# A change to a kernel

A Trainium2 kernel in Tile. Each change is traced through the code before it is run; then its result is given, and at the end why.

## The inputs

From the reference program:

~~~python
D_MODEL = 1024
BATCH = 1
SEQ = 1024
DEPTH = 1
SSD_HEADS = 16
SSD_HEAD_DIM = 64
SSD_WIDTH = SSD_HEADS * SSD_HEAD_DIM
SSD_GROUPS = 2
SSD_STATE = 128
CONV_WIDTH = 4
CHUNK = 128
CONV_CH = SSD_WIDTH + 2 * SSD_GROUPS * SSD_STATE
ATT_HEADS = 16
ATT_HEAD_DIM = 64
ATT_WIDTH = ATT_HEADS * ATT_HEAD_DIM
Q_BLOCK = 128
MIX_WIDTH = SSD_WIDTH + ATT_WIDTH
IN_SIZES = (SSD_WIDTH, CONV_CH, SSD_HEADS, ATT_WIDTH, ATT_WIDTH, ATT_WIDTH, ATT_HEADS)
IN_WIDTH = sum(IN_SIZES)
D_FF = 4 * D_MODEL
EPS = 1e-5
kernel_name = "hymba_ssd_fox_sqrelu_block"
_first_inputs = setup_inputs
_narrow_inputs = setup_inputs
~~~

The reference program's inputs, by name, type and shape:

~~~text
x: float32 [1, 1024, 1024]
norm_mix_w: float32 [1, 1024]
w_in: float32 [1, 1024, 5664]
conv_w: float32 [1, 4, 1536]
conv_b: float32 [1, 1536]
dt_bias: float32 [1, 16]
a_log: float32 [1, 16]
d_skip: float32 [1, 16]
ssd_norm_w: float32 [1, 1024]
f_bias: float32 [1, 16]
w_out: float32 [1, 2048, 1024]
norm_mlp_w: float32 [1, 1024]
w_up: float32 [1, 1024, 4096]
w_down: float32 [1, 4096, 1024]
norm_final_w: float32 [1024]
~~~

## The kernel

This version passes the check below. Parts that the changes do not touch are left out, as marked.

~~~python
# ... lines 1 to 3 stand in the diff
from concourse import mybir
from concourse._compat import with_exitstack
from concourse.masks import make_identity
F32 = mybir.dt.float32
F32R = mybir.dt.float32r
BF16 = mybir.dt.bfloat16
AF = mybir.ActivationFunctionType
ALU = mybir.AluOpType
AX = mybir.AxisListType
P = 128
T = 1024
D = 1024
NK = D // P
NT = T // P
SSD_W = 1024
NH = 16
HD = 64
GW = 512
GH = 8
COL_Z = 0
COL_X = 1024
COL_B = 2048
COL_C = 2304
COL_DT = 2560
COL_Q = 2576
COL_K = 3600
COL_V = 4624
COL_F = 5648
FF = 4096
NF = FF // P
EPS = 1e-5
NEG = -1e30
@with_exitstack
def tile_hymba_block(
    ctx: ExitStack,
    tc: tile.TileContext,
    x: bass.AP,
    norm_mix_w: bass.AP,
    w_in: bass.AP,
    conv_w: bass.AP,
    conv_b: bass.AP,
    dt_bias: bass.AP,
    a_log: bass.AP,
    d_skip: bass.AP,
    ssd_norm_w: bass.AP,
    f_bias: bass.AP,
    w_out: bass.AP,
    norm_mlp_w: bass.AP,
    w_up: bass.AP,
    w_down: bass.AP,
    norm_final_w: bass.AP,
    out: bass.AP,
):
    nc = tc.nc
    xin = x[0]
    win = w_in[0]
    wout = w_out[0]
# ... lines 61 to 63 left out
    cp = ctx.enter_context(tc.tile_pool(name="cp", bufs=1))
    mp = ctx.enter_context(tc.tile_pool(name="mp", bufs=1))
    sp = ctx.enter_context(tc.tile_pool(name="sp", bufs=2))
    dp = ctx.enter_context(tc.tile_pool(name="dp", bufs=1, space=bass.MemoryType.DRAM))
    pp = ctx.enter_context(tc.tile_pool(name="pp", bufs=1, space=bass.MemoryType.PSUM))
    BUFS = {"hT": 16, "ws": 2, "w": 6, "q": 12, "v": 4, "p": 4, "p0": 4, "t": 6, "y": 2, "vt": 1}
    PBUFS = {"d": 2, "s": 3, "t": 2, "v": 1}
    def sb(tag, shape, dt, name):
        return mp.tile(shape, dt, name=name, tag=tag, bufs=BUFS[tag])
    def small(shape, tag, name, bufs=4):
        return sp.tile(shape, F32, name=name, tag=tag, bufs=bufs)
    def ps(tag, name):
        return pp.tile([P, 512], F32, name=name, tag=tag, bufs=PBUFS[tag])
    def r32(ap):
        return ap.bitcast(F32)
    ident = cp.tile([P, P], F32, name="ident")
    make_identity(nc, ident)
    identb = cp.tile([P, P], BF16, name="identb")
    nc.vector.tensor_copy(identb, ident)
    ones = sb("t", [P, P], F32, "ones")
    nc.vector.memset(ones, 1.0)
    mask01 = cp.tile([P, P], F32, name="mask01")
    nc.gpsimd.affine_select(
        out=mask01, in_=ones, pattern=[[1, P]], compare_op=ALU.is_ge,
        fill=0.0, base=0, channel_multiplier=-1,
# ... lines 89 to 92 left out
    nc.gpsimd.affine_select(
        out=maskf, in_=zero, pattern=[[-1, P]], compare_op=ALU.is_ge,
        fill=NEG, base=0, channel_multiplier=1,
    )
    maskb = cp.tile([P, P], BF16, name="maskb")
# ... lines 98 to 110 left out
    def conv_wt(j, ct):
        return prm[:, j * 12 + ct:j * 12 + ct + 1]
    def conv_bs(ct):
        return prm[:, 48 + ct:49 + ct]
    def mixw(k):
        return prm[:, 60 + k:61 + k]
    def ssdw(k):
        return prm[:, 68 + k:69 + k]
    def mlpw(k):
        return prm[:, 76 + k:77 + k]
    dskip = cp.tile([P, NH], F32, name="dskip")
# ... lines 122 to 140 left out
    def wload(src, name):
        ws = sb("ws", [P, NK, P], F32, f"ws_{name}")
        if not isinstance(src, (list, tuple)):
            src = [(src, 0, P)]
        for s, a, b in src:
            nc.sync.dma_start(out=ws[:, :, a:b], in_=s)
        return ws
    def wsplit(ws, name, th="w", tl="w"):
        wh = sb(th, list(ws.shape), F32R, f"wh_{name}")
        wl = sb(tl, list(ws.shape), F32R, f"wl_{name}")
        nc.gpsimd.tensor_scalar(out=wh, in0=ws, scalar1=1.0, scalar2=1.0, op0=ALU.mult, op1=ALU.mult)
        nc.vector.tensor_tensor(out=wl, in0=ws, in1=r32(wh), op=ALU.subtract)
        return wh, wl
    def wcols(w, c0, n=P):
        return w[:, c0:c0 + n].rearrange("(k p) c -> p k c", p=P)
    def norm_transpose(src_tiles, wt, hh, hl, th, name):
        for k in range(NK):
            pt = ps(("s", "t")[k % 2], f"nt_{name}_{th}_{k}")
# ... lines 159 to 162 left out
            dh = hh[k][:, th * 512:(th + 1) * 512]
            dl = hl[k][:, th * 512:(th + 1) * 512]
# ... lines 165 to 168 left out
    hh = [sb("hT", [P, T], F32R, f"hh{k}") for k in range(NK)]
    hl = [sb("hT", [P, T], F32R, f"hl{k}") for k in range(NK)]
    for th in range(2):
        xs_t = []
        for ti in range(4):
            tt = th * 4 + ti
            xt = sb("q", [P, D], F32, f"x{tt}")
            nc.sync.dma_start(out=xt, in_=xin[tt * P:(tt + 1) * P, :])
            sq = sb("p", [P, D], F32, f"xsq{tt}")
            ss = small([P, 1], "ss1", f"ss_x{tt}")
            nc.scalar.activation(sq, xt, AF.Square, accum_out=ss)
            rs = rstd_of(ss, D, f"x{tt}")
# ... lines 181 to 183 left out
    def proj_T(wh, wl, name, m=P):
        res = []
        for th in range(2):
            pd = ps("d", f"pj_{name}_{th}")
            n = 0
            for k in range(NK):
                for a, b in ((wh, hh), (wh, hl), (wl, hh)):
                    nc.tensor.matmul(
                        pd[:m], a[:, k, :], b[k][:, th * 512:(th + 1) * 512],
                        start=(n == 0), stop=(n == 3 * NK - 1),
                    )
                    n += 1
            res.append(pd)
            yield th, pd
    wdt = sb("p0", [P, NK, 32], F32, "wdt")
    nc.sync.dma_start(out=wdt[:, :, 0:16], in_=wcols(win, COL_DT, 16))
    nc.sync.dma_start(out=wdt[:, :, 16:32], in_=wcols(win, COL_F, 16))
    wdh = sb("p0", [P, NK, 32], F32R, "wdh")
    nc.gpsimd.tensor_scalar(out=wdh, in0=wdt, scalar1=1.0, scalar2=1.0, op0=ALU.mult, op1=ALU.mult)
    wdl = sb("p0", [P, NK, 32], F32R, "wdl")
    nc.vector.tensor_tensor(out=wdl, in0=wdt, in1=r32(wdh), op=ALU.subtract)
    raw_t = sb("q", [32, T], F32, "g_raw")
    for th, pd in proj_T(wdh, wdl, "dtf", 32):
        nc.scalar.copy(raw_t[:, th * 512:(th + 1) * 512], pd[:32])
    def gates():
        g3 = [P, NT, 32]
        pt = ps("t", "g_tr")
# ... lines 211 to 215 left out
        v_t = sb("p0", g3, F32, "g_v")
        nc.vector.tensor_tensor(out=v_t, in0=pt3, in1=row(hbias), op=ALU.add)
        nc.vector.tensor_tensor(out=v_t, in0=v_t, in1=row(hsgn), op=ALU.mult)
        e_t = sb("p0", g3, F32, "g_e")
        nc.vector.scalar_tensor_tensor(out=e_t, in0=v_t, scalar=-1.0, in1=v_t, op0=ALU.mult, op1=ALU.max)
        nc.scalar.activation(e_t, e_t, AF.Exp, scale=-1.0)
        s_t = sb("p0", g3, F32, "g_s")
        nc.vector.tensor_scalar_add(s_t, e_t, 2.0)
        nc.vector.reciprocal(s_t, s_t)
        nc.vector.tensor_tensor(out=s_t, in0=s_t, in1=e_t, op=ALU.mult)
        s2_t = sb("p0", g3, F32, "g_s2")
        nc.vector.tensor_tensor(out=s2_t, in0=s_t, in1=s_t, op=ALU.mult)
        l_t = e_t
        nc.vector.tensor_scalar_mul(l_t, s2_t, 2.0 / 15.0)
        for m in (13, 11, 9, 7, 5, 3):
            nc.vector.scalar_tensor_tensor(
                out=l_t, in0=l_t, scalar=2.0 / m, in1=s2_t, op0=ALU.add, op1=ALU.mult
            )
        nc.vector.scalar_tensor_tensor(out=l_t, in0=l_t, scalar=2.0, in1=s_t, op0=ALU.add, op1=ALU.mult)
        nc.vector.scalar_tensor_tensor(out=s_t, in0=v_t, scalar=0.0, in1=l_t, op0=ALU.max, op1=ALU.add)
        nc.vector.tensor_tensor(out=v_t, in0=s_t, in1=row(hdec), op=ALU.mult)
        sp_t = cp.tile([P, NT, NH], F32, name="g_sp")
        nc.vector.tensor_copy(sp_t, s_t[:, :, 0:NH])
        a_t = sb("q", [32, T], F32, "g_a")
        for hf in range(2):
            pa = ps("t", f"g_at{hf}")
            for c in range(4):
                nc.tensor.transpose(pa[0:32, c * P:(c + 1) * P], v_t[:, hf * 4 + c, :], ident)
            nc.scalar.copy(a_t[:, hf * 512:(hf + 1) * 512], pa[0:32])
        return sp_t, a_t
    sp_t, a_t = gates()
    on_t = sb("q", [32, T], F32, "g_on")
    nc.vector.memset(on_t, 1.0)
    c_t = sb("q", [32, T], F32, "g_c")
    nc.vector.tensor_tensor_scan(
        out=c_t, data0=on_t, data1=a_t, initial=0.0, op0=ALU.mult, op1=ALU.add
    )
    nc.vector.memset(on_t.rearrange("h (c l) -> h c l", l=P)[:, :, 0:1], 0.0)
    cum_t = sb("q", [32, T], F32, "g_cum")
    nc.vector.tensor_tensor_scan(
        out=cum_t, data0=on_t, data1=a_t, initial=0.0, op0=ALU.mult, op1=ALU.add
    )
    cum_d = dp.tile([16, T], F32, name="cum_d")
    nc.sync.dma_start(out=cum_d, in_=cum_t[0:16])
    cq_d = dp.tile([16, 4, T], F32, name="cq_d")
    ck_d = dp.tile([16, 4, T], F32, name="ck_d")
    c1 = sb("q", [32, T], F32R, "g_c1")
    nc.vector.tensor_copy(c1, c_t)
    c2 = sb("q", [32, T], F32R, "g_c2")
    nc.vector.tensor_tensor(out=c2, in0=c_t, in1=r32(c1), op=ALU.subtract)
    onr = sb("q", [32, T], F32R, "g_onr")
    nc.vector.tensor_scalar(out=onr, in0=c_t, scalar1=0.0, scalar2=1.0, op0=ALU.mult, op1=ALU.add)
    nc.sync.dma_start(out=cq_d[:, 0, :], in_=r32(c1[16:32]))
    nc.sync.dma_start(out=cq_d[:, 1, :], in_=r32(onr[16:32]))
    nc.sync.dma_start(out=cq_d[:, 2, :], in_=r32(c2[16:32]))
    nc.sync.dma_start(out=cq_d[:, 3, :], in_=r32(onr[16:32]))
    n1 = sb("q", [32, T], F32R, "g_n1")
    nc.vector.tensor_scalar_mul(n1, r32(c1), -1.0)
    n2 = sb("q", [32, T], F32R, "g_n2")
    nc.vector.tensor_scalar_mul(n2, r32(c2), -1.0)
    nc.sync.dma_start(out=ck_d[:, 0, :], in_=r32(onr[16:32]))
    nc.sync.dma_start(out=ck_d[:, 1, :], in_=r32(n1[16:32]))
    nc.sync.dma_start(out=ck_d[:, 2, :], in_=r32(onr[16:32]))
    nc.sync.dma_start(out=ck_d[:, 3, :], in_=r32(n2[16:32]))
    ce_d = dp.tile([16, NT], F32, name="ce_d")
    nc.sync.dma_start(
        out=ce_d, in_=cum_t[0:16].rearrange("h (c l) -> h c l", l=P)[:, :, P - 1]
    )
    cdb = cp.tile([P, NH, NT], F32, name="cdb")
    nc.sync.dma_start(
        out=cdb.rearrange("p h c -> p (h c)"),
        in_=ce_d.rearrange("h c -> (h c)").partition_broadcast(P),
    )
    pt = ps("t", "tq_cum")
    for c in range(NT):
        nc.tensor.transpose(pt[:, c * 32:(c + 1) * 32], cum_t[:, c * P:(c + 1) * P], ident[0:32, 0:32])
    tq = {"dt": sp_t}
    for nm in ("cum", "ecum", "dec"):
        tq[nm] = cp.tile([P, NT, NH], F32, name=f"tq_{nm}")
    nc.vector.tensor_copy(tq["cum"], pt[:, 0:256].rearrange("p (c h) -> p c h", h=32)[:, :, 0:NH])
    nc.scalar.activation(tq["ecum"], tq["cum"], AF.Exp)
    nc.vector.tensor_tensor(
        out=tq["dec"], in0=cdb.rearrange("p h c -> p c h"), in1=tq["cum"], op=ALU.subtract
    )
# ... lines 300 to 354 stand in the diff
                    wh, wl = whs[k // 4]
# ... lines 356 to 423 stand in the diff
                else:
                    nc.gpsimd.tensor_tensor(
                        out=nxt.rearrange("p (h d) -> p h d", d=HD),
                        in0=prev.rearrange("p (h d) -> p h d", d=HD),
# ... lines 428 to 622 stand in the diff
        nts = []
        for ti in range(4):
            tt = th * 4 + ti
            nt = sb("p", [P, D], F32, f"hn{tt}")
            ss = small([P, 1], "ss1", f"ss_m{tt}")
            nc.scalar.activation(nt, h1[tt], AF.Square, accum_out=ss)
            rs = rstd_of(ss, D, f"m{tt}")
            nc.vector.tensor_scalar_mul(nt, h1[tt], rs)
            nts.append(nt)
        norm_transpose(nts, mlpw, gh, gl, th, "m")
    wfb = sb("ws", [P, D], F32, "wfb")
    nc.sync.dma_start(out=wfb, in_=norm_final_w.partition_broadcast(P))
    FC = 2
    def mlp_up(c):
        us = []
        for f in range(FC):
            ff = c * FC + f
            ws = wload(wcols(wup, ff * P), f"up{ff}")
            wh, wl = wsplit(ws, f"up{ff}")
            row = []
            for th in range(2):
                pd = ps("d", f"pu{ff}_{th}")
                n = 0
                for k in range(NK):
                    for a, b in ((wh, gh), (wh, gl), (wl, gh)):
                        nc.tensor.matmul(
                            pd, a[:, k, :], b[k][:, th * 512:(th + 1) * 512],
                            start=(n == 0), stop=(n == 3 * NK - 1),
                        )
                        n += 1
                u = sb("t", [P, 512], F32, f"u{ff}_{th}")
                nc.scalar.activation(u, pd, AF.Relu)
                nc.gpsimd.tensor_tensor(out=u, in0=u, in1=u, op=ALU.mult)
                uu = sb("hT" if th == 0 else "p", [P, 2, 512], F32R, f"uu{ff}_{th}")
                nc.scalar.copy(uu[:, 0, :], u)
                nc.vector.tensor_tensor(out=uu[:, 1, :], in0=u, in1=r32(uu[:, 0, :]), op=ALU.subtract)
                row.append(uu)
            us.append(row)
        return us
    def mlp_wd(c):
        wd = []
        for f in range(FC):
            ff = c * FC + f
            ws = sb("ws", [P, D], F32, f"wsd{ff}")
            nc.sync.dma_start(out=ws, in_=wdown[ff * P:(ff + 1) * P, :])
            tg = "w" if c == NCH - 1 else "hT"
            wd.append(wsplit(ws, f"dn{ff}", th=tg, tl=tg))
        return wd
    def mlp_down(c, us, wd):
        for tt in range(NT):
            for dh in range(2):
                pd = ps("s", f"pn{c}_{tt}_{dh}")
                n = 0
                for f in range(FC):
                    a = us[f][tt // 4]
                    wh, wl = wd[f]
                    sl = slice((tt % 4) * P, (tt % 4 + 1) * P)
                    for ui, w in ((0, wh), (0, wl), (1, wh)):
                        nc.tensor.matmul(
                            pd, a[:, ui, sl], w[:, dh * 512:(dh + 1) * 512],
# ... lines 683 to 685 left out
                dst = h1[tt][:, dh * 512:(dh + 1) * 512]
                nc.vector.tensor_tensor(out=dst, in0=dst, in1=pd, op=ALU.add)
    NCH = NF // FC
    us = mlp_up(0)
    for c in range(NCH):
        wd = mlp_wd(c)
        nxt = mlp_up(c + 1) if c + 1 < NCH else None
        mlp_down(c, us, wd)
        us = nxt
    for tt in range(NT):
        ss = small([P, 1], "ss1", f"ss_f{tt}")
        sq = sb("p", [P, D], F32, f"fsq{tt}")
        nc.scalar.activation(sq, h1[tt], AF.Square, accum_out=ss)
        rs = rstd_of(ss, D, f"f{tt}")
        nc.vector.scalar_tensor_tensor(
            out=sq, in0=h1[tt], scalar=rs, in1=wfb, op0=ALU.mult, op1=ALU.mult
# ... lines 702 to 708 left out
def kernel(**inputs):
# ... lines 710 to 716 left out
    for name in _INS:
        a = _np.ascontiguousarray(inputs[name])
        arrays[f"in_{name}_dram"] = a
        args.append(
            nc.dram_tensor(f"in_{name}_dram", a.shape, _mybir.dt.from_np(a.dtype), kind="ExternalInput").ap()
        )
    for i, (shape, dtype) in enumerate(_OUTS):
        dt = _mybir.dt.from_np(_np.dtype(dtype))
        args.append(nc.dram_tensor(f"out_{i}_dram", shape, dt, kind="ExternalOutput").ap())
# ... lines 726 to 730 left out
~~~

## The check

Each version is built for the chip and then run in the instruction-level simulator with its race detector on. The run must end, and the outputs must be finite and agree with the reference within bounds. A version can fail by a data race, a semaphore race, a deadlock, NaN or inf, wrong values, a read of memory that it has not written, or a refusal by the build. The simulator fills memory that was never written with NaN and refuses most reads of bytes that still belong to an earlier tile. Tile gives a tile its slot at its first write; tiles of one tag take their slots in the order in which the code first writes them, while other ready work may be reordered; a deadlock over slots is found when the kernel is built. The race detector takes semaphore waits and drains, with what follows from them, as order. Queue order serves between TensorE's matmuls and transposes, except in the row-tile case below; on another engine it does not order a compute instruction's write after an earlier compute instruction's read, whatever the distance. It also counts as data races, when nothing orders them, two engines on one PSUM bank and 32-partition quadrant, reads included; two matmuls from different row tiles of one tiling mode into one bank and quadrant; and two Pool instructions in which different Q7 cores both read or both write the same 16 partitions, the cores being counted from each operand's start partition. A wait on an engine's compute instruction covers its earlier compute instructions. Most reads of SBUF or PSUM bytes last written under another tensor's name are refused, padding included.

## Change 1, to the kernel above

~~~diff
--- before.py
+++ after.py
@@ -1,3 +1,4 @@
+from collections import deque
 from contextlib import ExitStack
 import concourse.bass as bass
 import concourse.tile as tile
@@ -300,55 +301,122 @@
     nc.scalar.activation(tq["dec"], tq["dec"], AF.Exp)
     nc.scalar.activation(cdb, cdb, AF.Exp)
     yT_d = dp.tile([2 * SSD_W, T], F32, name="yT_d")
-    def xbc_tile(ct, name, tag="q"):
-        ws = wload(wcols(win, COL_X + ct * P), name)
-        wh, wl = wsplit(ws, name)
-        raw = sb("p", [P, T], F32, f"raw_{name}")
-        for th, pd in proj_T(wh, wl, name):
-            nc.scalar.copy(raw[:, th * 512:(th + 1) * 512], pd)
-        acc = sb("p", [P, T], F32, f"acc_{name}")
-        nc.gpsimd.tensor_scalar(
-            out=acc, in0=raw, scalar1=conv_wt(3, ct), scalar2=conv_bs(ct), op0=ALU.mult, op1=ALU.add
-        )
-        for s in (1, 2, 3):
-            nc.vector.scalar_tensor_tensor(
-                out=acc[:, s:], in0=raw[:, :T - s], scalar=conv_wt(3 - s, ct), in1=acc[:, s:],
-                op0=ALU.mult, op1=ALU.add,
+    pin = [False]
+    def mm(out, lhsT, rhs, start=True, stop=True):
+        i = nc.tensor.matmul(out, lhsT, rhs, start=start, stop=stop)
+        if pin[0]:
+            tc.keep_in_program_order(i)
+    def tr(out, in_, idn):
+        i = nc.tensor.transpose(out, in_, idn)
+        if pin[0]:
+            tc.keep_in_program_order(i)
+    queue = deque()
+    cur = [None]
+    def push(prep, body):
+        queue.append([prep, body, None, False])
+    def prepare(job):
+        if not job[3]:
+            job[2] = job[0]() if job[0] else None
+            job[3] = True
+    def fill(n):
+        while n > 0:
+            if cur[0] is None:
+                if not queue:
+                    return
+                job = queue.popleft()
+                prepare(job)
+                for nxt in list(queue)[:2]:
+                    prepare(nxt)
+                cur[0] = job[1](job[2])
+            try:
+                next(cur[0])
+                n -= 1
+            except StopIteration:
+                cur[0] = None
+    def drain():
+        fill(1 << 30)
+    def proj_mm(wh, wl, name, done):
+        for th in range(2):
+            pd = ps("d", f"pj_{name}_{th}")
+            n = 0
+            for k in range(NK):
+                for a, b in ((wh, hh), (wh, hl), (wl, hh)):
+                    mm(pd, a[:, k, :], b[k][:, th * 512:(th + 1) * 512], n == 0, n == 3 * NK - 1)
+                    n += 1
+                    if n < 3 * NK:
+                        yield
+            done(th, pd)
+            yield
+    def prep_cols(src, name):
+        return lambda: wsplit(wload(src, name), name)
+    def xbc_job(ct, name, res):
+        def body(w):
+            raw = sb("p", [P, T], F32, f"raw_{name}")
+            def done(th, pd):
+                nc.scalar.copy(raw[:, th * 512:(th + 1) * 512], pd)
+            yield from proj_mm(*w, name, done)
+            acc = sb("p", [P, T], F32, f"acc_{name}")
+            nc.gpsimd.tensor_scalar(
+                out=acc, in0=raw, scalar1=conv_wt(3, ct), scalar2=conv_bs(ct), op0=ALU.mult, op1=ALU.add
             )
-        o = sb(tag, [P, T], F32, f"xbc_{name}")
-        nc.scalar.activation(o, acc, AF.Silu)
-        return o
-    def ssd_inputs(g):
-        bT = xbc_tile(8 + g, f"b{g}")
-        cT = xbc_tile(10 + g, f"c{g}")
-        bn = sb("q", [P, NT, P], F32, f"bn{g}")
-        for hf in range(2):
-            pt = ps("t", f"pbn{g}_{hf}")
-            for c in range(4):
-                cc = hf * 4 + c
-                nc.tensor.transpose(pt[:, c * P:(c + 1) * P], bT[:, cc * P:(cc + 1) * P], ident)
-            nc.scalar.copy(bn[:, hf * 4:hf * 4 + 4, :].rearrange("p c n -> p (c n)"), pt)
-        cbm = sb("q", [P, NT, P], F32, f"cbm{g}")
-        for hf in range(2):
-            pc = ps("s", f"pcb{g}_{hf}")
-            for c in range(4):
-                tsl = slice((hf * 4 + c) * P, (hf * 4 + c + 1) * P)
-                nc.tensor.matmul(pc[:, c * P:(c + 1) * P], bT[:, tsl], cT[:, tsl], start=True, stop=True)
-            nc.vector.tensor_tensor(
-                out=cbm[:, hf * 4:hf * 4 + 4, :], in0=pc.rearrange("p (c l) -> p c l", l=P),
-                in1=mask01.unsqueeze(1).to_broadcast([P, 4, P]), op=ALU.mult,
-            )
-        xT = [xbc_tile(4 * g + i, f"x{g}_{i}") for i in range(4)]
-        z = [sb("v", [P, 2, GW], F32, f"z{g}_{i}") for i in range(4)]
-        for cb in range(2):
+            for s in (1, 2, 3):
+                nc.vector.scalar_tensor_tensor(
+                    out=acc[:, s:], in0=raw[:, :T - s], scalar=conv_wt(3 - s, ct), in1=acc[:, s:],
+                    op0=ALU.mult, op1=ALU.add,
+                )
+            o = sb("q", [P, T], F32, f"xbc_{name}")
+            nc.scalar.activation(o, acc, AF.Silu)
+            res[name[:-1] if name[0] != "x" else name[2:]] = o
+        push(prep_cols(wcols(win, COL_X + ct * P), name), body)
+    def bc_job(g, res):
+        def body(_):
+            bT, cT = res["b"], res["c"]
+            bn = sb("q", [P, NT, P], F32, f"bn{g}")
+            for hf in range(2):
+                pt = ps("t", f"pbn{g}_{hf}")
+                for c in range(4):
+                    cc = hf * 4 + c
+                    tr(pt[:, c * P:(c + 1) * P], bT[:, cc * P:(cc + 1) * P], ident)
+                    if c % 2:
+                        yield
+                nc.scalar.copy(bn[:, hf * 4:hf * 4 + 4, :].rearrange("p c n -> p (c n)"), pt)
+            cbm = sb("q", [P, NT, P], F32, f"cbm{g}")
+            for hf in range(2):
+                pc = ps("t", f"pcb{g}_{hf}")
+                for c in range(4):
+                    tsl = slice((hf * 4 + c) * P, (hf * 4 + c + 1) * P)
+                    mm(pc[:, c * P:(c + 1) * P], bT[:, tsl], cT[:, tsl])
+                    yield
+                nc.vector.tensor_tensor(
+                    out=cbm[:, hf * 4:hf * 4 + 4, :], in0=pc.rearrange("p (c l) -> p c l", l=P),
+                    in1=mask01.unsqueeze(1).to_broadcast([P, 4, P]), op=ALU.mult,
+                )
+            res["bn"], res["cbm"] = bn, cbm
+        push(None, body)
+    def xbc_jobs(g):
+        res = {}
+        xbc_job(8 + g, f"b{g}", res)
+        xbc_job(10 + g, f"c{g}", res)
+        xbc_job(4 * g, f"x{g}0", res)
+        bc_job(g, res)
+        for i in range(1, 4):
+            xbc_job(4 * g + i, f"x{g}{i}", res)
+        return res
+    def z_job(g, cb, tts, z):
+        def prep():
             whs = []
             for kh in range(2):
                 c0 = COL_Z + g * GW + cb * 256
                 src = win[kh * 512:(kh + 1) * 512, c0:c0 + 256].rearrange("(k p) c -> p k c", p=P)
-                ws = sb("ws", [P, 4, 256], F32, f"wsz{g}_{cb}_{kh}")
+                nm = f"z{g}_{cb}_{tts[0]}_{kh}"
+                ws = sb("ws", [P, 4, 256], F32, f"ws{nm}")
                 nc.sync.dma_start(out=ws, in_=src)
-                whs.append(wsplit(ws, f"z{g}_{cb}_{kh}"))
-            for tt in range(NT):
+                whs.append(wsplit(ws, nm))
+            return whs
+        def body(whs):
+            for tt in tts:
+                if tt // 2 not in z:
+                    z[tt // 2] = sb("v", [P, 2, GW], F32, f"z{g}_{tt // 2}")
                 pd = ps("d", f"pz{g}_{cb}_{tt}")
                 n = 0
                 for k in range(NK):
@@ -356,68 +424,75 @@
                     lh = hh[k][:, tt * P:(tt + 1) * P]
                     ll = hl[k][:, tt * P:(tt + 1) * P]
                     for a, b in ((lh, wh), (lh, wl), (ll, wh)):
-                        nc.tensor.matmul(
-                            pd[:, :256], a, b[:, k % 4, :], start=(n == 0), stop=(n == 3 * NK - 1)
-                        )
+                        mm(pd[:, :256], a, b[:, k % 4, :], n == 0, n == 3 * NK - 1)
                         n += 1
+                        if n % 2 == 0 and n < 3 * NK:
+                            yield
                 nc.scalar.activation(z[tt // 2][:, tt % 2, cb * 256:(cb + 1) * 256], pd[:, :256], AF.Silu)
-        return cT, cbm, bn, xT, z
-    def ssd_scan(g, cT, cbm, bn, xT, z):
+                yield
+        push(prep, body)
+    def hb3(ap):
+        return ap.unsqueeze(2).to_broadcast([P, GH, HD])
+    def ssd_scan(g, res, z, nfill):
         h0 = g * GH
+        cT, cbm, bn = res["c"], res["cbm"], res["bn"]
+        xT = [res[str(i)] for i in range(4)]
+        eb, xd, py_in = {}, {}, {}
+        def decay(c):
+            e = sb("p", [P, GH, P], F32, f"eb{g}_{c}")
+            nc.sync.dma_start(out=e, in_=cum_d[h0:h0 + GH, c * P:(c + 1) * P].partition_broadcast(P))
+            for h in range(GH):
+                cs = tq["cum"][:, c, h0 + h:h0 + h + 1]
+                nc.vector.tensor_scalar(
+                    out=e[:, h, :], in0=e[:, h, :], scalar1=cs, scalar2=cs, op0=ALU.min, op1=ALU.subtract
+                )
+            nc.scalar.activation(e, e, AF.Exp)
+            nc.gpsimd.tensor_tensor(
+                out=e, in0=e, in1=cbm[:, c, :].unsqueeze(1).to_broadcast([P, GH, P]), op=ALU.mult
+            )
+            eb[c] = e
+        def inputs(c):
+            px = ps("t", f"px{g}_{c}")
+            for i in range(4):
+                tr(px[:, i * P:(i + 1) * P], xT[i][:, c * P:(c + 1) * P], ident)
+            px3 = px.rearrange("p (h d) -> p h d", d=HD)
+            xdt = sb("t", [P, GH, HD], F32, f"xdt{g}_{c}")
+            nc.vector.tensor_tensor(out=xdt, in0=px3, in1=hb3(tq["dt"][:, c, h0:h0 + GH]), op=ALU.mult)
+            dxs = sb("y", [P, GH, HD], F32, f"dxs{g}_{c}")
+            nc.vector.tensor_tensor(out=dxs, in0=px3, in1=hb3(dskip[:, h0:h0 + GH]), op=ALU.mult)
+            xdec = None
+            if c < NT - 1:
+                xdec = sb("t", [P, GH, HD], F32, f"xdec{g}_{c}")
+                nc.gpsimd.tensor_tensor(
+                    out=xdec, in0=xdt, in1=hb3(tq["dec"][:, c, h0:h0 + GH]), op=ALU.mult
+                )
+            xd[c] = xdt, dxs, xdec
+        def put(c):
+            yf = py_in.pop(c)
+            py = ps("v", f"py{g}_{c}")
+            for i in range(4):
+                tr(py[:, i * P:(i + 1) * P], yf[:, i * P:(i + 1) * P], ident)
+            yt = sb("p0", [P, 4, P], F32, f"yt{g}_{c}")
+            nc.scalar.copy(yt.rearrange("p i t -> p (i t)"), py)
+            nc.sync.dma_start(
+                out=yT_d[g * GW:(g + 1) * GW, c * P:(c + 1) * P].rearrange("(i p) t -> p i t", p=P), in_=yt
+            )
+        decay(0)
+        inputs(0)
         prev = None
         for c in range(NT):
             nm = f"{g}_{c}"
             tsl = slice(c * P, (c + 1) * P)
-            eb = sb("p", [P, GH, P], F32, f"eb{nm}")
-            nc.sync.dma_start(out=eb, in_=cum_d[h0:h0 + GH, tsl].partition_broadcast(P))
-            for h in range(GH):
-                cs = tq["cum"][:, c, h0 + h:h0 + h + 1]
-                nc.vector.tensor_scalar(
-                    out=eb[:, h, :], in0=eb[:, h, :], scalar1=cs, scalar2=cs,
-                    op0=ALU.min, op1=ALU.subtract,
-                )
-            nc.scalar.activation(eb, eb, AF.Exp)
-            nc.gpsimd.tensor_tensor(
-                out=eb, in0=eb, in1=cbm[:, c, :].unsqueeze(1).to_broadcast([P, GH, P]), op=ALU.mult
-            )
-            px = ps("t", f"px{nm}")
-            for i in range(4):
-                nc.tensor.transpose(px[:, i * P:(i + 1) * P], xT[i][:, tsl], ident)
-            px3 = px.rearrange("p (h d) -> p h d", d=HD)
-            def hb3(ap):
-                return ap.unsqueeze(2).to_broadcast([P, GH, HD])
-            xdt = sb("t", [P, GH, HD], F32, f"xdt{nm}")
-            nc.vector.tensor_tensor(out=xdt, in0=px3, in1=hb3(tq["dt"][:, c, h0:h0 + GH]), op=ALU.mult)
-            dxs = sb("y", [P, GH, HD], F32, f"dxs{nm}")
-            nc.vector.tensor_tensor(out=dxs, in0=px3, in1=hb3(dskip[:, h0:h0 + GH]), op=ALU.mult)
-            pb = ps("s", f"pb{nm}")
-            for h in range(GH):
-                nc.tensor.matmul(
-                    pb[:, h * HD:(h + 1) * HD], eb[:, h, :], xdt[:, h, :], start=True, stop=True
-                )
-            t1 = dxs
-            if c > 0:
-                po = ps("s", f"po{nm}")
-                nc.tensor.matmul(po, cT[:, tsl], prev, start=True, stop=True)
-                t2 = sb("t", [P, GH, HD], F32, f"yo{nm}")
-                nc.vector.tensor_tensor(
-                    out=t2, in0=po.rearrange("p (h d) -> p h d", d=HD),
-                    in1=hb3(tq["ecum"][:, c, h0:h0 + GH]), op=ALU.mult,
-                )
-                nc.gpsimd.tensor_tensor(out=dxs, in0=dxs, in1=t2, op=ALU.add)
-            y = sb("t", [P, GH, HD], F32, f"y{nm}")
-            yf = y.rearrange("p h d -> p (h d)")
-            nc.vector.tensor_tensor(
-                out=yf, in0=pb, in1=t1.rearrange("p h d -> p (h d)"), op=ALU.add
-            )
-            nc.vector.tensor_tensor(out=yf, in0=yf, in1=z[c // 2][:, c % 2, :], op=ALU.mult)
+            if c + 1 < NT:
+                decay(c + 1)
+            fill(nfill[0])
+            if c + 1 < NT:
+                inputs(c + 1)
+            xdt, dxs, xdec = xd.pop(c)
+            e = eb.pop(c)
             if c < NT - 1:
-                xdec = sb("t", [P, GH, HD], F32, f"xdec{nm}")
-                nc.gpsimd.tensor_tensor(out=xdec, in0=xdt, in1=hb3(tq["dec"][:, c, h0:h0 + GH]), op=ALU.mult)
                 pa = ps("s", f"pa{nm}")
-                nc.tensor.matmul(
-                    pa, bn[:, c, :], xdec.rearrange("p h d -> p (h d)"), start=True, stop=True
-                )
+                mm(pa, bn[:, c, :], xdec.rearrange("p h d -> p (h d)"))
                 nxt = sb("t", [P, GW], F32, f"st{nm}")
                 if c == 0:
                     nc.scalar.copy(nxt, pa)
@@ -428,195 +503,298 @@
                         in1=hb3(cdb[:, h0:h0 + GH, c]), op=ALU.mult,
                     )
                     nc.vector.tensor_tensor(out=nxt, in0=nxt, in1=pa, op=ALU.add)
+            if c > 0:
+                po = ps("s", f"po{nm}")
+                mm(po, cT[:, tsl], prev)
+                t2 = sb("p0", [P, GH, HD], F32, f"yo{nm}")
+                nc.vector.tensor_tensor(
+                    out=t2, in0=po.rearrange("p (h d) -> p h d", d=HD),
+                    in1=hb3(tq["ecum"][:, c, h0:h0 + GH]), op=ALU.mult,
+                )
+                nc.gpsimd.tensor_tensor(out=dxs, in0=dxs, in1=t2, op=ALU.add)
+            fill(nfill[1])
+            pb = ps("s", f"pb{nm}")
+            for h in range(GH):
+                mm(pb[:, h * HD:(h + 1) * HD], e[:, h, :], xdt[:, h, :])
+            if c < NT - 1:
                 prev = nxt
+            yf = sb("p0", [P, GW], F32, f"y{nm}")
+            nc.vector.tensor_tensor(out=yf, in0=pb, in1=dxs.rearrange("p h d -> p (h d)"), op=ALU.add)
+            nc.vector.tensor_tensor(out=yf, in0=yf, in1=z[c // 2][:, c % 2, :], op=ALU.mult)
             ss = small([P, 1], "ss1", f"ss_{nm}")
-            sq = sb("p0", [P, GW], F32, f"ysq{nm}")
-            nc.scalar.activation(sq, yf, AF.Square, accum_out=ss)
+            nc.scalar.activation(e[:, 0:4, :].rearrange("p h l -> p (h l)"), yf, AF.Square, accum_out=ss)
             rs = rstd_of(ss, GW, f"s{nm}")
             nc.scalar.activation(yf, yf, AF.Copy, scale=rs)
-            py = ps("v", f"py{nm}")
-            for i in range(4):
-                nc.tensor.transpose(py[:, i * P:(i + 1) * P], yf[:, i * P:(i + 1) * P], ident)
-            yt = sb("p0", [P, 4, P], F32, f"yt{nm}")
-            nc.scalar.copy(yt.rearrange("p i t -> p (i t)"), py)
-            nc.sync.dma_start(
-                out=yT_d[g * GW:(g + 1) * GW, tsl].rearrange("(i p) t -> p i t", p=P), in_=yt
+            py_in[c] = yf
+            if c > 0:
+                put(c - 1)
+            fill(nfill[2])
+        fill(nfill[0])
+        put(NT - 1)
+    qks, vs = {}, {}
+    def qk_job(h):
+        def body(w):
+            q1 = sb("q", [P, T], F32R, f"q1_{h}")
+            q2 = sb("q", [P, T], F32R, f"q2_{h}")
+            k1 = sb("q", [P, T], F32R, f"k1_{h}")
+            k2 = sb("q", [P, T], F32R, f"k2_{h}")
+            nc.gpsimd.dma_start(out=q2[64:68, :], in_=cq_d[h])
+            nc.gpsimd.dma_start(out=k2[64:68, :], in_=ck_d[h])
+            def done(th, pd):
+                s = slice(th * 512, (th + 1) * 512)
+                nc.scalar.activation(q1[0:64, s], pd[0:64], AF.Copy, scale=0.125)
+                nc.scalar.copy(k1[64:128, s], pd[64:128])
+                nc.vector.scalar_tensor_tensor(
+                    out=q1[64:128, s], in0=pd[0:64], scalar=0.125, in1=r32(q1[0:64, s]),
+                    op0=ALU.mult, op1=ALU.subtract,
+                )
+                nc.vector.tensor_tensor(
+                    out=k2[0:64, s], in0=pd[64:128], in1=r32(k1[64:128, s]), op=ALU.subtract
+                )
+                for o, i in ((q2, q1[0:64]), (k1, k1[64:128])):
+                    nc.gpsimd.tensor_scalar(
+                        out=o[0:64, s], in0=r32(i[:, s]), scalar1=1.0, scalar2=1.0,
+                        op0=ALU.mult, op1=ALU.mult,
+                    )
+            yield from proj_mm(*w, f"qk{h}", done)
+            qks[h] = q1, q2, k1, k2
+        push(
+            prep_cols(
+                [(wcols(win, COL_Q + h * HD, HD), 0, HD), (wcols(win, COL_K + h * HD, HD), HD, P)], f"qk{h}"
+            ),
+            body,
+        )
+    def v_job(pr):
+        def body(w):
+            v2 = [sb("v", [P, NT, P], F32R, f"v{pr}_{a}") for a in range(2)]
+            vts = []
+            def done(hf, pd):
+                vt = sb("vt", [P, 512], F32, f"vt{pr}_{hf}")
+                nc.scalar.copy(vt, pd)
+                vts.append(vt)
+            def turn(hf):
+                pt = ps("d", f"pv{pr}_{hf}")
+                for j in range(4):
+                    tr(pt[:, j * P:(j + 1) * P], vts[hf][:, j * P:(j + 1) * P], ident)
+                p3 = pt.rearrange("p (j e) -> p j e", e=P)
+                for a in range(2):
+                    src = p3[:, :, a * HD:(a + 1) * HD]
+                    dh = v2[a][:, hf * 4:hf * 4 + 4, 0:HD]
+                    dl = v2[a][:, hf * 4:hf * 4 + 4, HD:P]
+                    nc.scalar.copy(dh, src)
+                    nc.vector.tensor_tensor(out=dl, in0=src, in1=r32(dh), op=ALU.subtract)
+            n = 0
+            for _ in proj_mm(*w, f"v{pr}", done):
+                n += 1
+                if n == 36:
+                    turn(0)
+                yield
+            yield
+            yield
+            turn(1)
+            vs[pr] = v2
+        push(prep_cols(wcols(win, COL_V + pr * P), f"v{pr}"), body)
+    scores = {}
+    def s_unit(h, i):
+        q1, q2, k1, k2 = qks[h]
+        nm = f"{h}_{i}"
+        qs = slice(i * P, (i + 1) * P)
+        n = (i + 1) * P
+        pt = sb("p", [P, T], F32, f"p{nm}") if i >= 4 else sb("p0", [P, 512], F32, f"p{nm}")
+        nb = (n + 511) // 512
+        mx = small([P, 2], "mx", f"mx{nm}")
+        sm = small([P, 2], "sm", f"sm{nm}")
+        ss = []
+        for b in range(nb):
+            b0, b1 = b * 512, min(n, b * 512 + 512)
+            w = b1 - b0
+            last = b == nb - 1
+            s = ps("s", f"s{nm}_{b}")
+            mm(s[:, :w], q1[:, qs], k1[:, b0:b1], True, False)
+            mm(s[:, :w], q2[0:68, qs], k2[0:68, b0:b1], False, not last)
+            if last:
+                mm(s[:, w - P:w], identb, maskb, False, True)
+            nc.vector.reduce_max(out=mx[:, b:b + 1], in_=s[:, :w], axis=AX.X)
+            ss.append((s, b0, w))
+        if nb == 1:
+            nc.vector.tensor_scalar_mul(mx[:, 0:1], mx[:, 0:1], -1.0)
+        else:
+            nc.vector.tensor_scalar(
+                out=mx[:, 0:1], in0=mx[:, 0:1], scalar1=mx[:, 1:2], scalar2=-1.0,
+                op0=ALU.max, op1=ALU.mult,
             )
-    def qk_proj(h):
-        ws = wload(
-            [(wcols(win, COL_Q + h * HD, HD), 0, HD), (wcols(win, COL_K + h * HD, HD), HD, P)], f"qk{h}"
+        for b, (s, b0, w) in enumerate(ss):
+            nc.scalar.activation(
+                pt[:, b0:b0 + w], s[:, :w], AF.Exp, bias=mx[:, 0:1], accum_out=sm[:, b:b + 1]
+            )
+        rs = small([P, 1], "rs", f"rs{nm}")
+        if nb == 1:
+            nc.vector.reciprocal(rs, sm[:, 0:1])
+        else:
+            nc.vector.tensor_tensor(out=rs, in0=sm[:, 0:1], in1=sm[:, 1:2], op=ALU.add)
+            nc.vector.reciprocal(rs, rs)
+        nc.gpsimd.tensor_scalar(
+            out=pt[:, :n], in0=pt[:, :n], scalar1=rs, scalar2=1.0, op0=ALU.mult, op1=ALU.mult
         )
-        wh, wl = wsplit(ws, f"qk{h}")
-        q1 = sb("q", [P, T], F32R, f"q1_{h}")
-        q2 = sb("q", [P, T], F32R, f"q2_{h}")
-        k1 = sb("q", [P, T], F32R, f"k1_{h}")
-        k2 = sb("q", [P, T], F32R, f"k2_{h}")
-        nc.gpsimd.dma_start(out=q2[64:68, :], in_=cq_d[h])
-        nc.gpsimd.dma_start(out=k2[64:68, :], in_=ck_d[h])
-        for th, pd in proj_T(wh, wl, f"qk{h}"):
-            s = slice(th * 512, (th + 1) * 512)
-            nc.scalar.activation(q1[0:64, s], pd[0:64], AF.Copy, scale=0.125)
-            nc.scalar.copy(k1[64:128, s], pd[64:128])
-            nc.vector.scalar_tensor_tensor(
-                out=q1[64:128, s], in0=pd[0:64], scalar=0.125, in1=r32(q1[0:64, s]),
-                op0=ALU.mult, op1=ALU.subtract,
-            )
-            nc.vector.tensor_tensor(out=k2[0:64, s], in0=pd[64:128], in1=r32(k1[64:128, s]), op=ALU.subtract)
-        for o, i in ((q2, q1[0:64]), (k1, k1[64:128])):
-            nc.gpsimd.tensor_scalar(
-                out=o[0:64], in0=r32(i), scalar1=1.0, scalar2=1.0, op0=ALU.mult, op1=ALU.mult
-            )
-        return q1, q2, k1, k2
-    def v_proj(pr):
-        ws = wload(wcols(win, COL_V + pr * P), f"v{pr}")
-        wh, wl = wsplit(ws, f"v{pr}")
-        vs = [sb("v", [P, NT, P], F32R, f"v{pr}_{a}") for a in range(2)]
-        for hf, pd in proj_T(wh, wl, f"v{pr}"):
-            vt = sb("vt", [P, 512], F32, f"vt{pr}_{hf}")
-            nc.scalar.copy(vt, pd)
-            pt = ps("d", f"pv{pr}_{hf}")
-            for j in range(4):
-                nc.tensor.transpose(pt[:, j * P:(j + 1) * P], vt[:, j * P:(j + 1) * P], ident)
-            p3 = pt.rearrange("p (j e) -> p j e", e=P)
-            for a in range(2):
-                src = p3[:, :, a * HD:(a + 1) * HD]
-                dh = vs[a][:, hf * 4:hf * 4 + 4, 0:HD]
-                dl = vs[a][:, hf * 4:hf * 4 + 4, HD:P]
-                nc.scalar.copy(dh, src)
-                nc.vector.tensor_tensor(out=dl, in0=src, in1=r32(dh), op=ALU.subtract)
-        return vs
-    def attend(h, qk, v):
-        q1, q2, k1, k2 = qk
-        for g in range(2):
-            pts = []
-            for ii in range(4):
-                i = g * 4 + ii
-                nm = f"{h}_{i}"
-                qs = slice(i * P, (i + 1) * P)
-                n = (i + 1) * P
-                pt = sb("p", [P, T], F32, f"p{nm}") if g else sb("p0", [P, 512], F32, f"p{nm}")
-                nb = (n + 511) // 512
-                mx = small([P, 2], "mx", f"mx{nm}")
-                sm = small([P, 2], "sm", f"sm{nm}")
-                ss = []
-                for b in range(nb):
-                    b0, b1 = b * 512, min(n, b * 512 + 512)
-                    w = b1 - b0
-                    last = b == nb - 1
-                    s = ps("s", f"s{nm}_{b}")
-                    nc.tensor.matmul(s[:, :w], q1[:, qs], k1[:, b0:b1], start=True, stop=False)
-                    nc.tensor.matmul(s[:, :w], q2[0:68, qs], k2[0:68, b0:b1], start=False, stop=not last)
-                    if last:
-                        nc.tensor.matmul(s[:, w - P:w], identb, maskb, start=False, stop=True)
-                    nc.vector.reduce_max(out=mx[:, b:b + 1], in_=s[:, :w], axis=AX.X)
-                    ss.append((s, b0, w))
-                if nb == 1:
-                    nc.vector.tensor_scalar_mul(mx[:, 0:1], mx[:, 0:1], -1.0)
-                else:
-                    nc.vector.tensor_scalar(
-                        out=mx[:, 0:1], in0=mx[:, 0:1], scalar1=mx[:, 1:2], scalar2=-1.0,
-                        op0=ALU.max, op1=ALU.mult,
-                    )
-                for b, (s, b0, w) in enumerate(ss):
-                    nc.scalar.activation(
-                        pt[:, b0:b0 + w], s[:, :w], AF.Exp, bias=mx[:, 0:1], accum_out=sm[:, b:b + 1]
-                    )
-                rs = small([P, 1], "rs", f"rs{nm}")
-                if nb == 1:
-                    nc.vector.reciprocal(rs, sm[:, 0:1])
-                else:
-                    nc.vector.tensor_tensor(out=rs, in0=sm[:, 0:1], in1=sm[:, 1:2], op=ALU.add)
-                    nc.vector.reciprocal(rs, rs)
-                nc.gpsimd.tensor_scalar(
-                    out=pt[:, :n], in0=pt[:, :n], scalar1=rs, scalar2=1.0, op0=ALU.mult, op1=ALU.mult
-                )
-                pts.append(pt)
-            po = ps("v", f"o{h}_{g}")
-            nj = 4 * g + 4
-            for j in range(nj):
-                i0 = max(0, j - 4 * g)
-                w0 = i0 * P
-                tp = ps("t", f"tp{h}_{g}_{j}")
-                for ii in range(i0, 4):
-                    nc.tensor.transpose(tp[:, ii * P:(ii + 1) * P], pts[ii][:, j * P:(j + 1) * P], ident)
-                ph = sb("t", [P, 512], F32R, f"ph{h}_{g}_{j}")
-                pl = sb("t", [P, 512], F32R, f"pl{h}_{g}_{j}")
-                nc.scalar.copy(ph[:, w0:], tp[:, w0:])
-                nc.vector.tensor_tensor(out=pl[:, w0:], in0=tp[:, w0:], in1=r32(ph[:, w0:]), op=ALU.subtract)
-                nc.tensor.matmul(po[:, w0:], v[:, j, :], ph[:, w0:], start=(j == 0), stop=False)
-                nc.tensor.matmul(po[:, w0:], v[:, j, :], pl[:, w0:], start=False, stop=(j == nj - 1))
+        scores[h, i] = pt
+    turned = {}
+    def tp_step(h, g, j):
+        i0 = max(0, j - 4 * g)
+        w0 = i0 * P
+        tp = ps("t", f"tp{h}_{g}_{j}")
+        for ii in range(i0, 4):
+            tr(tp[:, ii * P:(ii + 1) * P], scores[h, 4 * g + ii][:, j * P:(j + 1) * P], ident)
+        ph = sb("t", [P, 512], F32R, f"ph{h}_{g}_{j}")
+        pl = sb("t", [P, 512], F32R, f"pl{h}_{g}_{j}")
+        nc.scalar.copy(ph[:, w0:], tp[:, w0:])
+        nc.vector.tensor_tensor(out=pl[:, w0:], in0=tp[:, w0:], in1=r32(ph[:, w0:]), op=ALU.subtract)
+        turned[h, g, j] = ph, pl, w0
+    pos = {}
+    def pv_step(h, g, j):
+        nj = 4 * g + 4
+        v = vs[h // 2][h % 2]
+        if j == 0:
+            pos[h, g] = ps("v", f"o{h}_{g}")
+        po = pos[h, g]
+        ph, pl, w0 = turned.pop((h, g, j))
+        mm(po[:, w0:], v[:, j, :], ph[:, w0:], j == 0, False)
+        mm(po[:, w0:], v[:, j, :], pl[:, w0:], False, j == nj - 1)
+        if j == nj - 1:
             ob = sb("y", [64, 512], F32, f"ob{h}_{g}")
             nc.scalar.copy(ob, po[64:128])
             nc.vector.tensor_tensor(out=ob, in0=ob, in1=po[0:64], op=ALU.add)
             nc.sync.dma_start(
                 out=yT_d[SSD_W + h * HD:SSD_W + (h + 1) * HD, g * 512:(g + 1) * 512], in_=ob
             )
-    sin0 = ssd_inputs(0)
-    ssd_scan(0, *sin0)
-    sin1 = ssd_inputs(1)
-    ssd_scan(1, *sin1)
-    vs, qks = {}, {}
-    AHEAD = 2
-    def project(h):
-        if h < NH:
-            if h % 2 == 0:
-                vs[h // 2] = v_proj(h // 2)
-            qks[h] = qk_proj(h)
-    for h in range(AHEAD):
-        project(h)
-    for h in range(NH):
-        attend(h, qks.pop(h), vs[h // 2][h % 2])
-        project(h + AHEAD)
-    h1 = []
-    for tt in range(NT):
-        t = sb("q", [P, D], F32, f"h1_{tt}")
-        nc.sync.dma_start(out=t, in_=xin[tt * P:(tt + 1) * P, :])
-        h1.append(t)
+    def s_cost(i):
+        c = 0
+        for b0 in range(0, (i + 1) * P, 512):
+            w = min((i + 1) * P - b0, 512)
+            c += 2 * max(w, 256)
+        return c + P
     EG = 4
-    for eg in range(16 // EG):
-        wo = []
-        for e in range(EG):
-            ee = eg * EG + e
-            ws = sb("ws", [P, D], F32, f"wso{ee}")
-            nc.sync.dma_start(out=ws, in_=wout[ee * P:(ee + 1) * P, :])
-            wh = sb("hT", [P, D], F32R, f"who{ee}")
-            wl = sb("hT", [P, D], F32R, f"wlo{ee}")
-            nc.gpsimd.tensor_scalar(out=wh, in0=ws, scalar1=1.0, scalar2=1.0, op0=ALU.mult, op1=ALU.mult)
-            nc.vector.tensor_tensor(out=wl, in0=ws, in1=r32(wh), op=ALU.subtract)
-            wo.append((wh, wl))
-        for th in range(2):
-            ys = []
+    h1 = {}
+    def oproj_jobs(eg):
+        def prep():
+            wo = []
             for e in range(EG):
                 ee = eg * EG + e
-                yr = sb("ws", [P, 512], F32, f"yr{ee}_{th}")
-                nc.sync.dma_start(out=yr, in_=yT_d[ee * P:(ee + 1) * P, th * 512:(th + 1) * 512])
-                yy = sb(("w", "v", "p", "w")[eg], [P, 2, 512], F32R, f"yy{ee}_{th}")
-                if ee < 8:
-                    nc.scalar.activation(yy[:, 0, :], yr, AF.Copy, scale=ssdw(ee))
-                    nc.vector.scalar_tensor_tensor(
-                        out=yy[:, 1, :], in0=yr, scalar=ssdw(ee), in1=r32(yy[:, 0, :]),
-                        op0=ALU.mult, op1=ALU.subtract,
-                    )
-                else:
-                    nc.scalar.copy(yy[:, 0, :], yr)
-                    nc.vector.tensor_tensor(out=yy[:, 1, :], in0=yr, in1=r32(yy[:, 0, :]), op=ALU.subtract)
-                ys.append(yy)
-            for ti in range(4):
-                tt = th * 4 + ti
-                for dh in range(2):
-                    pd = ps("d", f"po{eg}_{tt}_{dh}")
-                    n = 0
-                    for e in range(EG):
-                        a = ys[e]
-                        wh, wl = wo[e]
-                        for yi, w in ((0, wh), (0, wl), (1, wh)):
-                            nc.tensor.matmul(
-                                pd, a[:, yi, ti * P:(ti + 1) * P], w[:, dh * 512:(dh + 1) * 512],
-                                start=(n == 0), stop=(n == 3 * EG - 1),
-                            )
-                            n += 1
-                    dst = h1[tt][:, dh * 512:(dh + 1) * 512]
-                    nc.vector.tensor_tensor(out=dst, in0=dst, in1=pd, op=ALU.add)
+                ws = sb("ws", [P, D], F32, f"wso{ee}")
+                nc.sync.dma_start(out=ws, in_=wout[ee * P:(ee + 1) * P, :])
+                wo.append(wsplit(ws, f"o{ee}", th="hT", tl="hT"))
+            return wo
+        def body(wo):
+            for th in range(2):
+                ys = []
+                for e in range(EG):
+                    ee = eg * EG + e
+                    yr = sb("ws", [P, 512], F32, f"yr{ee}_{th}")
+                    nc.sync.dma_start(out=yr, in_=yT_d[ee * P:(ee + 1) * P, th * 512:(th + 1) * 512])
+                    yy = sb(("w", "v", "p", "w")[eg], [P, 2, 512], F32R, f"yy{ee}_{th}")
+                    if ee < 8:
+                        nc.scalar.activation(yy[:, 0, :], yr, AF.Copy, scale=ssdw(ee))
+                        nc.vector.scalar_tensor_tensor(
+                            out=yy[:, 1, :], in0=yr, scalar=ssdw(ee), in1=r32(yy[:, 0, :]),
+                            op0=ALU.mult, op1=ALU.subtract,
+                        )
+                    else:
+                        nc.scalar.copy(yy[:, 0, :], yr)
+                        nc.vector.tensor_tensor(out=yy[:, 1, :], in0=yr, in1=r32(yy[:, 0, :]), op=ALU.subtract)
+                    ys.append(yy)
+                for ti in range(4):
+                    tt = th * 4 + ti
+                    if tt not in h1:
+                        h1[tt] = sb("q", [P, D], F32, f"h1_{tt}")
+                        nc.sync.dma_start(out=h1[tt], in_=xin[tt * P:(tt + 1) * P, :])
+                    for dh in range(2):
+                        pd = ps("d", f"po{eg}_{tt}_{dh}")
+                        n = 0
+                        for e in range(EG):
+                            a = ys[e]
+                            wh, wl = wo[e]
+                            for yi, w in ((0, wh), (0, wl), (1, wh)):
+                                mm(
+                                    pd, a[:, yi, ti * P:(ti + 1) * P], w[:, dh * 512:(dh + 1) * 512],
+                                    n == 0, n == 3 * EG - 1,
+                                )
+                                n += 1
+                                if n < 3 * EG:
+                                    yield
+                        dst = h1[tt][:, dh * 512:(dh + 1) * 512]
+                        nc.vector.tensor_tensor(out=dst, in0=dst, in1=pd, op=ALU.add)
+                        yield
+        push(prep, body)
+    res0 = xbc_jobs(0)
+    drain()
+    z0 = {}
+    z_job(0, 0, range(NT), z0)
+    z_job(0, 1, range(NT), z0)
+    drain()
+    pin[0] = True
+    res1 = xbc_jobs(1)
+    ssd_scan(0, res0, z0, (14, 12, 12))
+    drain()
+    z1 = {}
+    z_job(1, 0, range(4), z1)
+    z_job(1, 1, range(4), z1)
+    drain()
+    z_job(1, 0, range(4, NT), z1)
+    z_job(1, 1, range(4, NT), z1)
+    qk_job(0)
+    v_job(0)
+    ssd_scan(1, res1, z1, (8, 8, 8))
+    drain()
+    qk_job(1)
+    for i in range(6):
+        s_unit(0, i)
+        fill(8)
+    drain()
+    steps = [(h, g, j) for h in range(NH) for g in range(2) for j in range(4 * g + 4)]
+    plan = {}
+    for h in range(NH):
+        plan[h, 0, 0] = (h, 6)
+        plan[h, 0, 1] = (h, 7)
+        if h + 1 < NH:
+            for i, j in ((0, 1), (1, 2), (2, 3), (3, 4), (4, 6), (5, 7)):
+                plan[h, 1, j] = (h + 1, i)
+    def width(h, g, j):
+        return 512 - P * max(0, j - 4 * g)
+    own = {}
+    for n, st in enumerate(steps):
+        c = 2 * width(*st)
+        if n + 1 < len(steps):
+            c += width(*steps[n + 1])
+        if st in plan:
+            c += s_cost(plan[st][1])
+        own[st] = c
+    target = sum(own[st] for st in steps if st[0] == 3) / 12 + 6 * 512
+    debt = 0.0
+    tp_step(*steps[0])
+    for n, st in enumerate(steps):
+        h, g, j = st
+        if g == 0 and j == 0:
+            if h + 2 < NH:
+                qk_job(h + 2)
+                if h % 2 == 0:
+                    v_job(h // 2 + 1)
+            elif h + 2 == NH:
+                oproj_jobs(0)
+        if n + 1 < len(steps):
+            tp_step(*steps[n + 1])
+        debt += max(0.0, target - own[st])
+        a = int(debt / 512 / 2)
+        fill(a)
+        if st in plan:
+            s_unit(*plan[st])
+        b = int(debt / 512) - a
+        fill(b)
+        debt -= 512 * (a + b)
+        pv_step(*st)
+    pin[0] = False
+    drain()
+    for eg in range(1, 4):
+        oproj_jobs(eg)
+    drain()
     gh = [sb("hT", [P, T], F32R, f"gh{k}") for k in range(NK)]
     gl = [sb("q" if k < 4 else "v", [P, T], F32R, f"gl{k}") for k in range(NK)]
     for th in range(2):
~~~

### Trace

1. The hunks, in order.
- The import adds `deque`.
- `mm`/`tr` wrap TensorE calls with `tc.keep_in_program_order`. `push`, `prepare`, `fill` and `drain` run projection jobs as generators.
- `proj_mm`, `xbc_job`, `bc_job` and `z_job` replace `xbc_tile` and `ssd_inputs` (tags `ws` 2, `w` 6, `q` 12, `p` 4, `v` 4; PSUM `d` 2, `t` 2).
- `ssd_scan` is software-pipelined over chunks (tags `p`, `t` 6, `y` 2, `p0` 4; PSUM `s` 3, `v` 1).
- `qk_job`, `v_job`, `s_unit`, `tp_step` and `pv_step` split up the attention.
- `oproj_jobs(eg)` replaces the output projection loop (`hT` 16, `ws` 2, yy in `w`/`v`/`p`/`w`, `h1` in `q`).
- The driver sets the order of jobs and the number of fill units.

2. Job names and results. `name[:-1] if name[0] != "x" else name[2:]` gives "b", "c" and "0".."3" for b0, c0, x00..x03. `bc_job` reads `res["b"]` after both b and c are popped, and `ssd_scan(0)` comes after `drain()`. No missing key here.

3. `q` during scan 0. Live from group 0 are cT, bn, cbm and four xT, 7 tiles. b1, c1, x10, bn1 and cbm1 make 12, and x11 takes b1's slot. Is x12 stuck? A projection takes 48 units and `bc_job` 12, so x12 ends at unit 252. Chunk c starts at unit 38c, so 252 is in chunk 6 (228 to 266). `inputs(7)` and the last `pa`, which reads bn, come at unit 242, and `decay(7)` has read cbm. Slots are free, so this closes.

4. Other tags in the scan.
- `p`: eb c, eb c+1, raw, acc = 4.
- `t`: xdt and xdec for two chunks, prev, nxt = 6.
- `p0`: y of c-1, yo, y of c, yt = at most 4.
- `y`: dxs of two chunks = 2.

Each fits with releases taken in program order. The Square output goes into `e[:, 0:4, :]` after the `pb` matmuls read e, a dependency that Tile tracks.

5. z of group 1. Two jobs cover tt 4..7, each 4 × 12 = 48 units. Chunk 4 reads `z[2]` after 4·24+16 = 112 units, past the 60 at which tt 4, cb 1 is written. v0's `turn(0)` falls at unit 96+48+36 = 180, in chunk 7. By then z1[0] and z1[1] are dead, so `v` holds at most 4. `q` holds 7 + 4 = 11. All are written before being read.

6. Look-ahead over `w`. `prepare` runs for the popped job and `list(queue)[:2]`. Three ordinary jobs need 6 tiles, exactly 6. A z job needs 4, so z+z asks for 8. Does that lock? The second z job's `wh` writes wait for the first job's matmuls. Those matmuls need only their own weights, hh/hl, a `d` bank and a `v` tile, none of which comes from a write queued behind the blocked ones. The z body takes nothing from `ws` or `w`, and other ready work may pass the blocked one. It closes.

7. Attention supply. Own costs of a head sum to 24576, average 2048, target 5120. That gives 36864/512 = 72 units per head, against (48+48+50)/2 = 73 needed. Does the deficit reach a KeyError? qk(2m+1) ends at position 146m and is needed at step (2m,1,1), where supply is at least 144m + 31. For m = 7 that is 1039 against 1022. v_m ends at 146m-48 and is needed at about 144m+3: for m = 7, 974 against 1011. Both exist in time. `q` holds qk h, h+1 and h+2 = 12. In `p`, scores (h+1,4) are written after `tp_step(h,1,7)`, so 4 suffices.

8. `oproj_jobs(0)`. It is pushed at h = 14 behind qk15, with 14 of qk15's units left (1022-1008), and is popped alone. Its 8 `hT` tiles wait for hh/hl, which qk15 finishes. qk14 dies at step (14,0,1), so `q` then needs qk15's 4 + h1's 8 = 12. Its yr tiles are written after its own four wso tiles, which release once split. This closes, and the `drain()` after the loop finishes it.

9. The last job group: `for eg in range(1, 4): oproj_jobs(eg)` then `drain()`. `fill` pops eg 1, calls `prepare(job)`, then `for nxt in list(queue)[:2]: prepare(nxt)`, which prepares eg 2 and eg 3, all before `cur[0] = job[1](job[2])` runs any of eg 1's body. Each `prep` does four `wsplit(ws, f"o{ee}", th="hT", tl="hT")`, 8 `hT` tiles:
- eg 1: tiles 1 to 8
- eg 2: tiles 9 to 16
- eg 3: tiles 17 to 24

`BUFS` gives `hT` 16. Tile 17 (wh of o12) needs a release, and the earliest can only come from eg 1's matmuls, the last readers of its wo.

10. Can eg 1's matmuls run meanwhile, as the z job's could? Their left operand is `yy`, made from `yr = sb("ws", [P, 512], F32, f"yr{ee}_{th}")`. That is tag `ws`, 2 slots, and yr4_0 is first written in the code after wso12, wso13, wso14 and wso15. First writes in one tag keep code order. wso12 and wso13 take the two `ws` slots once wso10 and wso11 are split. wso12 is released only after `wh` and `wl` of o12 are written from it, and those need `hT` tiles 17 and 18. wso14 therefore gets no slot, nor does yr4_0 behind it.

11. The cycle: yr4_0 waits for `ws` behind wso14; wso14 waits for the split of wso12; that split waits for an `hT` slot; the slot waits for eg 1's matmuls; those wait for yy4_0 and so for yr4_0. Could eg 2 release `hT` instead? Its yr tiles come later still. Could slots be left from hh/hl or eg 0? The count already assumes all 16 are free. `pin[0] = False` changes nothing, because the cycle runs through slots rather than TensorE order. The old loop took 8 `hT` tiles per eg and wrote its yr tiles before the next eg's wso, so it had no such cycle.

12. Remaining places. `d` (2) holds an open pd plus `pv`. `vt` (1) is read by `turn(0)` at n = 36, before `done(1)` at 48. The MLP code is unchanged. The `qk_job` GpSimd `tensor_scalar` ops read and write SBUF only, as they must since the Trainium skill's page "PSUM — Partial Sum Buffer" bars GpSimd from PSUM.

13. Weighing. Steps 3 to 8 close, while steps 9 to 11 give a cycle between `hT` and `ws` that holds on every schedule. It is met while slots are assigned, before any simulation. The forecast is a deadlock at build, from preparing eg 3 ahead of eg 1's body.

Verdict before the run: it deadlocks (chance of passing: 4 in 100).

### Result

The version deadlocked.

~~~text
DeadlockException: Deadlock detected!
Tile wso14_9477 (needed by I-9478, InstDMACopy from kernel.py::683) is waiting for a slot of tag 'ws' of pool 'mp' (bufs=2); all of that tag's slots are held by wso12_9465, wso13_9471.
Tile wh_o12_9467 (needed by I-9469, InstTensorScalarPtr from kernel.py::152) is waiting for a slot of tag 'hT' of pool 'mp' (bufs=16); all of that tag's slots are held by wh_o10_9455, wh_o11_9461, wh_o4_9419, wh_o5_9425, wh_o6_9431, wh_o7_9437, wh_o8_9443, wh_o9_9449, wl_o10_9456, wl_o11_9462, wl_o4_9420, wl_o5_9426, wl_o6_9432, wl_o7_9438, wl_o8_9444, wl_o9_9450.
If the tiles on a line above must be live at the same time, raise bufs= for their tag or give some of them another tag.
  line 904, in kernel: with _tile.TileContext(nc) as tc:
~~~

## Trying a fix

Steps 9 to 11 found it. The sixteen `hT` holders are wh/wl of o4 to o11, eg 1 and eg 2; wh_o12 is tile 17. wso12 and wso13 fill both `ws` slots, so wso14 waits, with eg 1's yr4_0 behind it. Look-ahead must stop at one output job.

~~~diff
--- before.py
+++ after.py
@@ -312,4 +312,5 @@
             tc.keep_in_program_order(i)
     queue = deque()
+    ahead = [2]
     cur = [None]
     def push(prep, body):
@@ -326,5 +327,5 @@
                 job = queue.popleft()
                 prepare(job)
-                for nxt in list(queue)[:2]:
+                for nxt in list(queue)[:ahead[0]]:
                     prepare(nxt)
                 cur[0] = job[1](job[2])
@@ -793,4 +794,5 @@
     pin[0] = False
     drain()
+    ahead[0] = 1
     for eg in range(1, 4):
         oproj_jobs(eg)
~~~

Eg 1 and eg 2 take 8 + 8 = 16 `hT` tiles. Eg 3 is prepared only after eg 1's body, so its tile 17 waits for matmuls whose yr tiles precede wso12 in `ws`. The cycle opens, and no tile or buffer is added. The main risk is a fault that the build stop hid, such as a race or a wrong value in the pipelined scan or attention, since nothing has been simulated yet. Chance of passing: 77 in 100.

The patched version passed the check.

The pass confirms that one job of look-ahead cures the deadlock, with results within bounds; the patched version was not run on a chip. It gives up only writing eg 3's loads and splits ahead of eg 1's body. "Look-ahead must stop at one output job" is too strong: yr tiles in another tag that has free slots by then would also break the cycle. The z jobs' look-ahead stays at two, and passed.

## Why change 1 failed

The deciding rules are that the tiles of one tag are first written in code order, and that a slot waits for its holder's last access; both come from the given Tile rules. Before the change, each pass of the output loop took 8 `hT` tiles and wrote its own `yr` tiles ahead of the next pass's weight tiles, so no split could wait for matmuls whose `yr` stood behind it.

On a chip. The build stops while the instructions are being ordered, so no program exists and nothing reaches a chip.

The trace in hindsight. The forecast of a deadlock was right. Step 9 decided it by counting 8, 16 and 24 `hT` tiles against 16, and steps 10 and 11 tied that shortage to `ws`; these deciding steps hold. Recounting gives 252 units for x12, 72 supplied against 73 needed per head, and 24576 for a head's cost, as written. Step 6 stops at "z+z asks for 8": popping the second scan's first z job also prepares qk0, which makes 10. Its argument still covers that case. The patched version leaves those places as they were and passed, which bears out that steps 3 to 8 close.

To carry over. When a look-ahead queue prepares later jobs before the current body runs, add up every prepared job's tiles per tag, and check whether the body's own first writes share a tag with those preps and stand behind them.
